# A change to a kernel

A Trainium2 kernel in raw Bass. Each change is traced through the code before it is run; then its result is given, and at the end why.

## The inputs

From the reference program:

~~~python
D_MODEL = 1024
BATCH = 1
SEQ = 512
DEPTH = 1
MIX_WIDTH = D_MODEL
MOBA_WIDTH = MIX_WIDTH // 2
MOBA_HEAD_DIM = 64
MOBA_HEADS = MOBA_WIDTH // MOBA_HEAD_DIM
MOBA_BLOCK = 256
MOBA_TOPK = 3
QUERY_CHUNK = 128
GDN_WIDTH = MIX_WIDTH - MOBA_WIDTH
GDN_HEAD_DIM = 128
GDN_HEADS = GDN_WIDTH // GDN_HEAD_DIM
GDN_CONV = 4
GDN_CHUNK = 64
IN_SPLITS = (MOBA_WIDTH,) * 4 + (GDN_WIDTH,) * 4 + (GDN_HEADS, GDN_HEADS)
IN_WIDTH = sum(IN_SPLITS)
RMS_EPS = 1e-6
NEG_INF = -1e30
A_HEADS = 4
A_DK = 128
A_DV = 128
A_CHUNK = 64
A_QK_W = A_HEADS * A_DK
A_V_W = A_HEADS * A_DV
B_HEADS = 8
B_KV_GROUPS = 2
B_HPG = B_HEADS // B_KV_GROUPS
B_HEAD_DIM = 64
B_Q_W = B_HEADS * B_HEAD_DIM
B_KV_W = B_KV_GROUPS * B_HEAD_DIM
CMP_LEN = 32
CMP_STRIDE = 16
CMP_HIDDEN = 256
SEL_LEN = 64
SEL_TOPK = 16
WINDOW = 512
Q_BLOCK = 128
FORCE_SCORE = 1e4
NEG = -1e30
ROPE_THETA = 500000.0
ROT_DIM = B_HEAD_DIM // 4
D_FF = 4 * D_MODEL
EPS = 1e-6
N_IN = int(sum(IN_SIZES))
def setup_inputs(seed=0):
    out = dict(first_inputs(seed))
    for name, value in second_inputs(seed + 1).items():
        if name != "x":
            out[name + "_2"] = value
    return out
def setup_inputs(seed=0):
    import zlib
    import numpy as np
    out = dict(_drawn_inputs(seed))
    spreads = {}
    factors = {'norm1_g_2': 5.4,
     'lb_param_2': 2.814,
     'hgrn_norm_g_2': 8.0,
     'cmp_pe_k_2': 8.0,
     'cmp_pe_v_2': 38.128,
     'cmp_w1_k_2': 2.87,
     'cmp_w2_k_2': 2.875,
     'norm2_g_2': 14.184,
     'final_g_2': 7.791}
    for name, (base, spread) in spreads.items():
        noise = np.random.default_rng([zlib.crc32(name.encode()), seed]).standard_normal(out[name].shape)
        drawn = base * np.exp(spread * noise) if base else spread * noise
        out[name] = __import__('jax').numpy.asarray(drawn.astype(out[name].dtype))
    for name, factor in factors.items():
        out[name] = (out[name] * factor).astype(out[name].dtype)
    return out
~~~

## The kernel

This version passes the check below. Parts that the changes do not touch are left out, as marked.

~~~python
from contextlib import ExitStack
import numpy as np
import concourse.bass as bass
from concourse import mybir
F32 = mybir.dt.float32
F32R = mybir.dt.float32r
I32 = mybir.dt.int32
ALU = mybir.AluOpType
ACT = mybir.ActivationFunctionType
AX = mybir.AxisListType.X
P = 128
T = 512
NT = T // P
# ... lines 14 to 19 left out
HG, DG = 4, 128
# ... lines 21 to 69 left out
CONST_COLS, N_CONST = _columns(
    [("ident", P), ("tri", P), ("ones", P), ("future", P), ("rope_swap", P)]
# ... lines 72 to 74 left out
PARAM_COLS, N_PARAM = _columns(
    [("norm_pre", KD), ("norm1", KD), ("norm2", KD), ("conv", 48), ("gdn_norm", 1), ("hgrn_norm", 1),
     ("lb", 8), ("a_log", HG), ("dt_bias", HG)])
def constant_table():
    c = np.zeros((P, N_CONST), np.float32)
    def put(name, value):
        a, b = CONST_COLS[name]
        c[:, a:b] = value
    row, col = np.arange(P)[:, None], np.arange(P)[None, :]
    put("ident", row == col)
    put("tri", row <= col)
    put("ones", 1.0)
    put("future", np.where(col >= row, 0.0, -BIG))
    swap = np.zeros((P, P), np.float32)
    for g in (0, DH):
        for d in range(8):
            swap[g + d + 8, g + d] = -1.0
            swap[g + d, g + d + 8] = 1.0
    put("rope_swap", swap)
    in_block, block_col = row % DH, np.arange(DH)[None, :]
    put("ident_blocks", in_block == block_col)
    for s in LEVELS[:6]:
        put(f"level{s}", (block_col // (2 * s) == in_block // (2 * s)) & (block_col // s % 2 == 1)
            & (in_block // s % 2 == 0))
    dist = row + (T - P) - np.arange(T)[None, :]
    put("alibi", np.where(dist >= 0, 0.5 * dist, BIG))
    put("causal", np.where(dist >= 0, 0.0, BIG))
    t = np.arange(NT)[None, :, None] * P + np.arange(P)[:, None, None]
    cc = np.arange(CMP_C)[None, None, :]
    seen = (16 * cc + 31 <= t) & (cc < N_CMP)
    put("cmp_hide", np.where(seen, 0.0, BIG).reshape(P, -1))
    put("cmp_keep", seen.reshape(P, -1))
    inv = (500000.0 ** (-np.arange(0, 16, 2) / 16)).astype(np.float32)
    d = np.arange(P) % DH
    put("inv_freq", np.where(d < 16, inv[d % 8], 0.0)[:, None])
    return c
def slab_units(w):
    k, n = w.shape
    w = np.pad(w, ((0, 0), (0, NC - n))) if n < NC else w
    return w.reshape(k // (2 * P), 2, P, NC).transpose(0, 2, 1, 3).reshape(-1, P, 2 * NC)
def by_partition(v):
    return v.reshape(-1, P).T
def two_blocks(nc, units, consts, params, x, w_ba, norm_post, final_g, positions, pe_kv, w1_kv, w2_kv, out):
    ctx = ExitStack()
    base = (nc.sbuf_base + 31) // 32 * 32
    KB = 1024
    def sb(name, shape, dtype, at):
        return nc.alloc_sbuf_tensor_at(name, shape, dtype, offset=base + int(at * KB))
    with ctx:
        def sem(name):
# ... lines 125 to 130 stand in the diff
        w_hi = sb("w_hi", [P, PARTS, 2, NC], F32R, 32)
        w_lo = sb("w_lo", [P, PARTS, 2, NC], F32R, 40)
        X = sb("residual", [P, NT, D], F32, 48)
        ht_hi = sb("ht_hi", [P, KD, T], F32R, 64)
        ht_lo = sb("ht_lo", [P, KD, T], F32R, 80)
        def const(name):
            a, b = CONST_COLS[name]
            return C[:, a:b]
        def param(name, k=0, n=1):
            a = PARAM_COLS[name][0] + k
            return PAR[:, a:a + n]
        ident = const("ident")
        PB = sb("feature_major", [P, 20, T], F32, 96)
        PA = sb("token_major", [P, 3, NT, NC], F32, 136)
        V1, Z1, DZ = PA[:, 0], PA[:, 1], PA[:, 2]
        xn = sb("normalized", [P, NT, D], F32, 160)
        wba = sb("w_ba_sb", [P, KD, 8], F32, 176)
        wba_hi = sb("w_ba_hi", [P, KD, P], F32R, 177)
        wba_lo = sb("w_ba_lo", [P, KD, P], F32R, 181)
        ba_row = sb("ba_row", [P, T], F32, 185)
        conv4 = sb("conv_sum", [P, 4, T], F32, 188)
        diag = sb("rstd_diagonal", [P, T], F32, 204)
        KM = sb("gdn_k_tok", [P, HG, NT, DG], F32, 160)
        VM = sb("gdn_v_tok", [P, HG, NT, DG], F32, 168)
        GO = sb("gdn_out", [P, NT, HG, DG], F32, 112)
        g_names = ("KT", "TG", "IB", "EG", "DEC", "AT", "INT", "QD", "KBG", "KDEC", "VB", "U", "TI", "S")
        G = {n: sb(f"gdn_{n}", [P, HG, DG], F32, 176 + 2 * i) for i, n in enumerate(g_names)}
        sq = sb("gdn_squares", [P, 4, NT, DG], F32, 196)
        G["VN"] = sb("gdn_new_values", [P, HG, DG], F32, 204)
        G["WN"] = G["DEC"]
        g_first = {"MA0": "TG", "MA1": "IB", "XS": "EG", "TB": "TI"}
        g_second = {"UB": "IB", "CROSS": "EG", "AB": "TI"}
# ... lines 163 to 168 stand in the diff
        q_st1 = [sb("q_split_1_even", [P, 2, T], F32R, 128), sb("q_split_1_odd", [P, 2, T], F32R, 132)]
        pr1 = sb("probs", [P, 4, T], F32, 180)
        pt1 = sb("probs_t", [P, 2, T], F32, 188)
        alibi = [sb("alibi_even", [P, T], F32, 176), sb("alibi_odd", [P, T], F32, 200)]
        mixed = sb("mixed", [P, NT, D], F32, 96)
        post_w = sb("norm_post_sb", [P, D], F32, 196)
        acc = [nc.alloc_psum_tensor(f"acc{b}", [P, NC], F32) for b in range(4)]
        aux = [nc.alloc_psum_tensor(f"aux{b}", [P, NC], F32) for b in range(4)]
        consts_in, ident_in, params_in = sem("consts_in"), sem("ident_in"), sem("params_in")
        diag_ready, row_summed, row_ready = sem("diag_ready"), sem("row_summed"), sem("row_ready")
        x_in = [sem(f"x_in{q}") for q in range(4)]
        wait_passed = sem("wait_passed")
        small_in = sem("small_in")
        raw_in = [sem(f"raw_in{j}") for j in range(RING)]
        hi_split = sem("hi_split")
        w_split = sem("w_split")
        unit_used = sem("unit_used")
        acc_ready = [sem(f"acc_ready{b}") for b in range(3)]
        acc_out = [sem(f"acc_out{b}") for b in range(4)]
        dve = sem("dve_step")
        flipped = sem("flipped")
        flip_hi = sem("flip_hi")
        flip_lo = sem("flip_lo")
        stored = sem("stored")
        class Steps:
            def __init__(self, eng, semaphore):
                self.eng, self.sem, self.at, self.made = eng, semaphore, 0, 0
            def __call__(self, instruction):
                self.at = self.at + 1
                self.made += 1
                instruction.then_inc(self.sem, 1)
                self.eng.wait_ge(self.sem, self.at)
            def loop(self, count, per, first=0):
                start = self.at
                with self.eng.Fori(first, first + count) as i:
                    self.at = i * per + (start - first * per)
                    before = self.made
                    yield i
                    assert self.made - before == per, (self.made - before, per)
                self.at = start + count * per
# ... lines 209 to 215 left out
        def weight_piece(pe, unit, j, b, k0, hi, lo, slab, first, last, tokens_out, halves=(0, 1)):
# ... lines 217 to 221 left out
            for kk in halves:
                k = k0 + kk
                cols = slice(b * P, (b + 1) * P)
# ... lines 225 to 260 left out
        def flip_chunk(pe, source, k, n):
# ... lines 262 to 264 left out
            for t in range(NT):
                done = nc.tensor.transpose(aux[k % 4][:, t * P:(t + 1) * P], source(t, k), ident)
# ... lines 267 to 276 left out
        def opening_slab(pe, unit, slab, tokens_out, count, chunk_ready, rows):
# ... lines 278 to 291 left out
            nc.tensor.matmul(aux[0][:], const("ones"), diag[:], start=True, stop=True).then_inc(row_summed, 1)
# ... lines 293 to 295 left out
                act.wait_ge(flipped, count + k + 1)
                nc.scalar.activation(hi[:, k], aux[k % 4][:], ACT.Copy, scale=weight(k)).then_inc(flip_hi, 1)
        def flip_lo_chunk(eng, hi, lo, k, count, weight):
            eng.wait_ge(flip_hi, count + k + 1)
            nc.vector.scalar_tensor_tensor(out=lo[:, k], in0=aux[k % 4][:], scalar=weight(k),
                                           in1=hi[:, k].bitcast(F32), op0=ALU.mult,
                                           op1=ALU.subtract).then_inc(flip_lo, 1)
        def flip_lo_part(eng, hi, lo, chunks, count, weight):
            for k in range(chunks):
                flip_lo_chunk(eng, hi, lo, k, count, weight)
        FLIP1, FLIP_MIXED = 0, KD
        FLIP2 = FLIP_MIXED + KD
        FLIP_A, FLIP_B = FLIP2 + KD, FLIP2 + KD + 4
        FLIP3 = FLIP_B + 4
        def rsqrt(step, v, y, t):
            step(nc.vector.tensor_scalar(y.bitcast(I32), v.bitcast(I32), -0.5, float(0x5f3759df),
                                         ALU.mult, ALU.add))
            for _ in range(3):
                step(nc.vector.scalar_tensor_tensor(out=t, in0=y, scalar=-0.5, in1=y,
                                                    op0=ALU.mult, op1=ALU.mult))
                step(nc.vector.tensor_tensor(t, t, v, ALU.mult))
                step(nc.vector.scalar_tensor_tensor(out=y, in0=t, scalar=1.5, in1=y,
                                                    op0=ALU.add, op1=ALU.mult))
        def rstd_diagonal(step):
            for t in range(NT):
                done = nc.vector.tensor_scalar(diag[:, t * P:(t + 1) * P], ident, rstd[:, t:t + 1], None, ALU.mult)
                if t < NT - 1:
                    step(done)
            done.then_inc(diag_ready, 1)
        def rstd_row(eng, rows):
            eng.wait_ge(row_summed, rows + 1)
            nc.vector.tensor_copy(R[:], aux[0][:]).then_inc(row_ready, 1)
            eng.wait_ge(row_ready, rows + 1)
        def small(a, n):
            return SMALL[:, a:a + n]
        ff_scale = small(348, 4)
        ss, rstd, tmp4 = small(0, 4), small(4, 4), small(8, 4)
# ... lines 333 to 338 stand in the diff
        q_staged = sem("q_staged")
        scored = sem("scored")
        biased = sem("biased")
        probs = sem("probs_ready")
        probs_flipped = sem("probs_flipped")
        probs_out = sem("probs_out")
        weighed = sem("weighed")
        values_used = sem("values_used")
        STEPS = H1 * NT
        MOBA, SELECTED, WINDOW = 0, STEPS, 2 * STEPS
        class Banks:
            def __init__(self, scores, flips, values, pr, pt):
                self.scores, self.flips, self.values = scores, flips, values
                self.pr, self.pt, self.ring = pr, pt, len(scores)
                self.lag = max(1, self.ring - 2)
        def attention_on_tensor(pe, first, steps, B, score, values, fill):
            def scores(n):
                if n >= steps:
                    return
                t = n % NT
                if n % 8 == 0:
                    pe.wait_ge(q_staged, first // 8 + n // 8 + 1)
                if n >= B.ring:
                    pe.wait_ge(biased, first + n - B.ring + 1)
                w = (t + 1) * P
                score(n, B.scores[n % B.ring][:, :w], slice(t * P, (t + 1) * P), w).then_inc(scored, 1)
            def flip(n):
                pe.wait_ge(probs, first + n + 1)
                if n >= len(B.flips):
                    pe.wait_ge(probs_out, first + n - len(B.flips) + 1)
                for j in range(n % NT + 1):
                    done = nc.tensor.transpose(B.flips[n % len(B.flips)][:, j * P:(j + 1) * P],
                                               B.pr[:, n % B.ring, j * P:(j + 1) * P], ident)
                done.then_inc(probs_flipped, 1)
            def weigh(n):
                t = n % NT
                pe.wait_ge(probs_out, first + n + 1)
# ... lines 376 to 409 left out
        def attention_on_vector(eng, first, steps, B, step, stage, parts, opened, bias, gate, result, beside):
            def staged(pair, part):
                done = stage(pair, part)
                if part < parts - 1:
# ... lines 414 to 438 left out
            for part in range(opened, parts):
                staged(0, part)
# ... lines 441 to 451 left out
        names = ("x_squares ba_split ba_product ba_row_out ba_flipped ba_tanh ba_in ba_exps "
                 "sp_log conv_done conv_silu k_split_1 go_rs_ready go_scaled g_flip g_copy g_square g_reduced gate_sums "
                 "gate_cols gate_exps gate_done tg_ready row_sums qk_ready e_ready dec_in dec_ready u0 "
                 "t0 t0_out masked merged x_ready x_out tx_ready solved wt_ready wn_out vn_ready vn_out "
                 "o_ready o_out o_square z_silu mixed_squares post_done go_done ").split()
        on = {n: sem(n) for n in names}
        def as_heads(bank):
            return bank[:].rearrange("p (h t) -> p h t", h=HG)
        def as_blocks(bank, rows=slice(0, P)):
            return bank[rows, 0:HG * DH].rearrange("p (h t) -> p h t", h=HG)
        def tile_of(buf, first, n):
            return buf[:, first:first + HG, bass.ts(n, P)]
        def heads(column):
            return column.rearrange("p (t h) -> p t h", h=HG)
        def spread(column, n):
            return column.unsqueeze(2).to_broadcast([P, HG, n])
        def each_head(table):
            return table.unsqueeze(1).to_broadcast([P, HG, table.shape[1]])
# ... lines 470 to 474 left out
        OA = sb("hgrn_out", [P, NT, HG, DG], F32, 152)
        hn = ("B", "E", "KD0", "KD1", "KT0", "KT1", "QL0", "QL1", "KL0", "KL1", "KTM", "AM", "SS", "SQ")
        HB = {n: sb(f"hgrn_{n}", [P, T], F32, 160 + 2 * i) for i, n in enumerate(hn)}
        LF = sb("hgrn_log_f", [P, HG, T], F32, 144)
# ... lines 479 to 511 left out
        last_y = [small(352 + t, 1) for t in range(NT)]
        c1, c2, h_ss, h_rs = small(16, 4), small(20, 4), small(32, 16), small(48, 16)
        neg_c1, decs = small(28, 4), (small(24, 4), small(12, 4))
        mn16, sm16 = small(64, 16), small(80, 16)
# ... lines 516 to 534 left out
        def rotate(pe, bank, ch):
            nc.tensor.matmul(bank[:], const("rope_swap"), PB2[:, ch], start=True, stop=True)\
                .then_inc(on["rot_ready"], 1)
        def hgrn_head_on_tensor(pe, h, fill):
            KD, KT, QL, KL = (HB[f"{n}{h % 2}"] for n in ("KD", "KT", "QL", "KL"))
# ... lines 540 to 545 left out
            for t in range(NT):
                done = nc.tensor.transpose(aux[0][:, t * P:(t + 1) * P], KL[:, t * P:(t + 1) * P], ident)
# ... lines 548 to 581 left out
        def pe_second(pe):
            pe.wait_ge(flip_hi, FLIP2 - 2)
            pe.wait_ge(flip_lo, FLIP2 - 2)
            for t in range(NT):
                pe.wait_ge(on["post_done"], t + 1)
                for k in range(2):
                    done = nc.tensor.transpose(aux[k][:, t * P:(t + 1) * P], residual_chunk(t, k), ident)
# ... lines 589 to 610 left out
            nc.tensor.matmul(aux[0][:], const("ones"), diag[:], start=True, stop=True).then_inc(row_summed, 1)
# ... lines 612 to 616 left out
            for h in range(HG):
# ... lines 618 to 666 left out
            for a in range(2):
                pe.wait_ge(on["c_probs"], a + 1)
                for t in range(2):
                    for g in range(2):
                        done = nc.tensor.transpose(aux[2 + a][:, (2 * t + g) * P:(2 * t + g + 1) * P],
                                                   pc[:, 2 * a + t, 4 * g:4 * g + 4], ident)
# ... lines 673 to 758 left out
        def act_second(act):
# ... lines 760 to 780 left out
            for h in range(HG):
# ... lines 782 to 795 left out
            for h in range(HG):
                hgrn_head_on_scalar(act, h)
                if h + 2 < HG:
# ... lines 799 to 840 left out
            for a in range(2):
                half = slice(2 * a, 2 * a + 2)
                act.wait_ge(on["c_shift"], a + 1)
                nc.scalar.activation(pc[:, half], lc[:, half], ACT.Exp).then_inc(on["c_exp"], 1)
            for a in range(2):
                half = slice(2 * a, 2 * a + 2)
# ... lines 847 to 884 left out
            nc.scalar.activation(small(364, 1), rstd[:, 0:1], ACT.Sqrt, scale=0.0)
# ... lines 886 to 904 left out
        def dve_second(eng, step):
# ... lines 906 to 910 left out
            def rotary_tables():
# ... lines 912 to 914 left out
                step(V.tensor_scalar(ang, turns, const("inv_freq"), None, ALU.mult))
                for s, quarter in ((0, 0.25), (1, 0.0)):
# ... lines 917 to 921 left out
                    for part in TWO_PI_PARTS[1:]:
                        step(V.scalar_tensor_tensor(out=red, in0=turns, scalar=-float(part), in1=red,
# ... lines 924 to 941 left out
            V.tensor_tensor(c1, param("lb", 0, 4), param("lb", 4, 4), ALU.subtract).then_inc(on["lb_in"], 1)
# ... lines 943 to 963 left out
            def hgrn_gates_on_vector(h):
                B, E, KD, KT, QL, KL = HB["B"], HB["E"], *(HB[f"{n}{h % 2}"] for n in ("KD", "KT", "QL", "KL"))
# ... lines 966 to 975 left out
                V.tensor_tensor(KT[:].rearrange("p (n s) -> p n s", s=CHUNKS),
                                b8[:, :, CHUNKS - 1:CHUNKS].to_broadcast([P, T // CHUNKS, CHUNKS]), b8,
                                ALU.subtract).then_inc(on["h_tail"], 1)
# ... lines 979 to 988 left out
                end = slice(CHUNKS - 1, CHUNKS)
# ... lines 990 to 996 left out
            def hgrn_head_on_vector(h):
                one, dec = slice(h, h + 1), decs[h % 2]
# ... lines 999 to 1003 left out
                mask = const("tri").bitcast(I32)
# ... lines 1005 to 1022 left out
            for h in range(HG):
                hgrn_head_on_vector(h)
                if h + 2 < HG:
# ... lines 1026 to 1040 left out
            eng.wait_ge(on["h_summed"], HG + 1)
            step(V.tensor_scalar(h_ss, h_ss, 1.0 / DG, EPS, ALU.mult, ALU.add))
            rsqrt(step, h_ss, h_rs, t32[:, 0:16])
            halves_of = (slice(0, DH), slice(DH, P))
            for g in range(2):
                step(V.tensor_copy(ks2[halves_of[g], :, g], PB2[halves_of[g], 13:15]))
            for g in range(2):
                V.tensor_tensor(ks2[halves_of[1 - g], :, g], PB2[halves_of[g], 13:15],
                                ks2[halves_of[g], :, g].bitcast(F32), ALU.subtract).then_inc(on["k_split_2"], 1)
# ... lines 1050 to 1062 left out
            for t in range(NT):
                step(V.tensor_tensor(OA[:, t], OA[:, t], spread(h_rs[:, t * HG:(t + 1) * HG], DG), ALU.mult))
# ... lines 1065 to 1083 left out
            for g in range(2):
                rows = slice(g * DH, (g + 1) * DH)
                step(V.tensor_copy(kcz[rows, g], aux[2][rows, g * CMP_C:(g + 1) * CMP_C]))
            for h in range(4):
                rows = slice(h * CMP_C, (h + 1) * CMP_C)
# ... lines 1089 to 1094 left out
            def tables_of(name, a):
                table = const(name)[:, 2 * a * CMP_C:2 * (a + 1) * CMP_C].rearrange("p (t c) -> p t c", t=2)
                return table.unsqueeze(2).to_broadcast([P, 2, 8, CMP_C])
            def per_row(column):
                return column.rearrange("p (t h) -> p t h", t=2)
            def each_column(column):
                return per_row(column).unsqueeze(3).to_broadcast([P, 2, 8, CMP_C])
            for a in range(2):
                half = slice(2 * a, 2 * a + 2)
# ... lines 1104 to 1109 left out
                V.tensor_tensor(lc[:, half], each_column(mn16), lc[:, half], ALU.subtract)\
                    .then_inc(on["c_shift"], 1)
            for a in range(2):
                half = slice(2 * a, 2 * a + 2)
# ... lines 1114 to 1121 left out
            def branch_stage(pair, part):
                g, q, both = part % 2, PB2[:, 8 + pair % 4], q_st2[pair % 2]
                own, other = halves_of[g], halves_of[1 - g]
                if part < 2:
                    return V.tensor_scalar(both[own, g], q[own], -DH ** -0.5, None, ALU.mult)
                return V.scalar_tensor_tensor(out=both[other, g], in0=q[own], scalar=-DH ** -0.5,
                                              in1=both[own, g].bitcast(F32), op0=ALU.mult, op1=ALU.subtract)
            for part in range(3):
                step(branch_stage(0, part))
# ... lines 1131 to 1139 left out
            def banks_beside(n):
                for p in range(pieces_by(n - 3), pieces_by(n - 2)):
                    slab, at = divmod(p, 16)
                    half, part = divmod(p - 48, 8)
                    if slab < 3 and at >= 12:
                        scale_gate(slab + 1, at - 12, *((gate_a, 4), (gate_b, 0), (gate_b, 4))[slab])
                    elif half >= 0 and part >= 4:
                        branch_a_out(half, part - 4)
# ... lines 1148 to 1156 left out
            attention_on_vector(eng, SELECTED, 2 * STEPS, branch_banks, step,
                                branch_stage, 4, 4, lambda n: const("causal"), branch_gate, branch_result, banks_beside)
            eng.wait_ge(on["gate_tanh"], 4)
            flip_lo_part(eng, yb_hi, yb_lo, 4, FLIP_B, lambda k: 1.0)
            def merged_lo(s, b):
                eng.wait_ge(on["mt_hi_s"], s * 4 + (b + 1))
                V.scalar_tensor_tensor(out=mt_lo[:, s * 4 + b], in0=gate_b[:, s * 4 + b], scalar=0.5,
                                       in1=mt_hi[:, s * 4 + b].bitcast(F32), op0=ALU.mult,
                                       op1=ALU.subtract).then_inc(on["mt_lo_s"], 1)
# ... lines 1166 to 1191 left out
            for f in range(FF_HALVES):
                with eng.Fori(0, FF1_SLABS) as i:
# ... lines 1194 to 1196 left out
                    for b in range(4):
                        eng.wait_ge(on["ffhi_s"], f * 16 + i * 4 + (b + 1))
                        V.tensor_tensor(ff_lo[:, i * 4 + b], ff_s[:, b], ff_hi[:, i * 4 + b].bitcast(F32),
                                        ALU.subtract).then_inc(on["fflo_s"], 1)
# ... lines 1201 to 1209 left out
            new = slice(NC, D)
# ... lines 1211 to 1239 left out
        def _(sp):
            rows = x.rearrange("(t p) d -> p t d", p=P)
            def columns_in(q):
                cols = slice(q * 2 * P, (q + 1) * 2 * P)
# ... lines 1244 to 1274 left out
        def _(pool):
            def split(unit, i, j, reused, pieces):
# ... lines 1277 to 1283 left out
                if pieces == 1:
                    done = nc.gpsimd.tensor_tensor(w_lo[:, slot], raw[:, j], w_hi[:, slot].bitcast(F32), ALU.subtract)
                else:
                    for kk in range(2):
                        for first in (0, NC // 2):
                            cols = slice(first, first + NC // 2)
                            done = nc.gpsimd.tensor_tensor(w_lo[:, slot, kk, cols], raw[:, j, kk, cols],
                                                           w_hi[:, slot, kk, cols].bitcast(F32), ALU.subtract)
                done.then_inc(w_split, 1)
            def after_mid_norm():
                pool.wait_ge(on["post_done"], NT)
            def beside_attention():
                for head in range(H1 - 2):
                    bias = alibi[head % 2]
                    pool.wait_ge(biased, MOBA + NT * (head + 1))
                    nc.gpsimd.tensor_scalar(bias[:], bias[:], 0.25, None, ALU.mult).then_inc(alibi_scaled, 1)
                    t = head - 2
                    if t >= 0:
                        if t == 0:
                            pool.wait_ge(on["go_rs_ready"], 1)
                            pool.wait_ge(on["z_silu"], 1)
                        nc.gpsimd.tensor_tensor(GO[:, t], GO[:, t], spread(go_rs[:, t * HG:(t + 1) * HG], DG),
                                                ALU.mult).then_inc(on["go_scaled"], 1)
                        pool.wait_ge(on["go_scaled"], t + 1)
                        nc.gpsimd.tensor_tensor(DZ[:, t], DZ[:, t], GO[:, t].rearrange("p h d -> p (h d)"),
                                                ALU.mult).then_inc(on["go_done"], 1)
            for j in range(RING):
                split(j, 0, j, j >= PARTS, 1)
            for first, last, pieces in ((UPS, U_O1, 4), (U_O1, U_O1 + RING, 4), (U_O1 + RING, U_B2, 4), (U_B2, U_B2 + RING, 4),
                                          (U_B2 + RING, U_O2, 4), (U_O2, N_UNITS, 1)):
                with pool.Fori(first // RING, last // RING) as i:
                    for j in range(RING):
                        if first == U_O1 and j == PARTS:
                            beside_attention()
                        if first == U_B2 and j == 1:
                            after_mid_norm()
                        split(i * RING + j, i, j, True, pieces)
        def delta_tile_on_tensor(pe, n, fill):
            def per_head(bank, left, right, start=True, stop=True):
                for h in range(HG):
# ... lines 1324 to 1331 stand in the diff
            per_head(aux[3], lambda h: G["KT"][:, h],
                     lambda h: PB[:, h, bass.ts(n, P)]).then_inc(on["qk_ready"], 1)
            fill(5)
            pe.wait_ge(on["u0"], n + 1)
            def per_block(bank, left, right):
                for h in range(HG):
                    for rows in blocks:
                        done = nc.tensor.matmul(bank[rows, h * DH:(h + 1) * DH], left[rows, h], right[rows, h],
                                                start=True, stop=True)
                return done
            upper, lower = blocks
            for h in range(HG):
                for rows in blocks:
                    done = nc.tensor.matmul(aux[0][rows, h * DH:(h + 1) * DH], G["UB"][rows, h], ident[rows, rows],
                                            start=True, stop=True)
            done.then_inc(on["t0"], 1)
            fill(1)
            pe.wait_ge(on["t0_out"], n + 1)
            for m in range(5):
                pe.wait_ge(on["masked"], n * 5 + m + 1)
                if m:
                    pe.wait_ge(on["merged"], n * 10 + 2 * m - 1)
                per_block(aux[1], G[f"MA{(m + 1) % 2}"], G["TB"]).then_inc(on["x_ready"], 1)
                fill(0.5)
                pe.wait_ge(on["x_out"], n * 6 + m + 1)
                if m:
                    pe.wait_ge(on["merged"], n * 10 + 2 * m)
                per_block(aux[2], G["UB"], G["XS"]).then_inc(on["tx_ready"], 1)
                per_block(aux[3], G["XS"], G["UB"]).then_inc(on["tx_ready"], 1)
                fill(0.5)
            pe.wait_ge(on["merged"], n * 10 + 9)
            for h in range(HG):
                done = nc.tensor.matmul(aux[1][lower, h * DH:(h + 1) * DH], G["CROSS"][upper, h], G["TB"][upper, h],
                                        start=True, stop=True)
            done.then_inc(on["x_ready"], 1)
            fill(0.5)
            pe.wait_ge(on["x_out"], n * 6 + 6)
            pe.wait_ge(on["merged"], n * 10 + 10)
            for h in range(HG):
# ... lines 1371 to 1378 left out
            for h in range(HG):
# ... lines 1380 to 1386 left out
            for h in range(HG):
# ... lines 1388 to 1393 left out
        def _(pe):
# ... lines 1395 to 1403 left out
            def flip_convolved(first, last):
                for n in range(first, last):
# ... lines 1406 to 1408 left out
                    for t in range(NT):
                        done = nc.tensor.transpose(aux[n % 2][:, t * P:(t + 1) * P],
                                                   PB[:, n, t * P:(t + 1) * P], ident)
# ... lines 1412 to 1421 left out
            for t in range(NT):
                done = nc.tensor.transpose(aux[3][:, t * 8:(t + 1) * 8], ba_row[0:8, t * P:(t + 1) * P],
                                           ident[0:8, 0:8])
# ... lines 1425 to 1428 left out
            nc.tensor.matmul(aux[2][:, 0:16], const("tri"), gcol, start=True, stop=True)
            nc.tensor.matmul(aux[2][:, 16:32], const("ones"), gcol, start=True,
# ... lines 1431 to 1457 left out
        def delta_tile_on_scalar(act, n, beside_root):
            act.wait_ge(on["row_sums"], n + 1)
            nc.scalar.activation(G["EG"][:], aux[0][:], ACT.Exp).then_inc(on["e_ready"], 1)
# ... lines 1461 to 1465 left out
            for m in range(6):
                rows = slice(0, P) if m < 5 else blocks[1]
# ... lines 1468 to 1474 left out
        def _(act):
# ... lines 1476 to 1520 left out
            nc.scalar.activation(nega, param("a_log", 0, HG), ACT.Exp).then_inc(on["ba_tanh"], 1)
# ... lines 1522 to 1560 left out
            nc.scalar.activation(small(364, 1), rstd[:, 0:1], ACT.Exp, scale=0.0)
# ... lines 1562 to 1566 left out
            nc.scalar.activation(small(364, 1), rstd[:, 0:1], ACT.Sqrt, scale=0.0)
# ... lines 1568 to 1580 left out
        def _(eng):
# ... lines 1582 to 1605 left out
            V.tensor_tensor(wba_lo[:, :, 0:8], wba[:], wba_hi[:, :, 0:8].bitcast(F32),
                            ALU.subtract).then_inc(on["ba_split"], 1)
            sums = ssq.rearrange("p (s t h) -> p s t h", s=2, h=HG)
# ... lines 1609 to 1623 left out
                V.scalar_tensor_tensor(out=conv4[:, b, 3:], in0=src[:, :T - 3], scalar=taps[:, 0:1],
                                       in1=conv4[:, b, 3:], op0=ALU.mult,
                                       op1=ALU.add).then_inc(on["conv_done"], 1)
            def sum_squares(n):
                eng.wait_ge(on["g_copy"] if n < 4 else on["g_square"], n + 1 if n < 4 else n - 3)
                V.tensor_reduce(sums[:, n // 4, :, n % 4], sq[:, n % 4], AX, ALU.add).then_inc(on["g_reduced"], 1)
            for i in step.loop(2, 12):
                projected(i)
                for b in range(4):
                    convolve(i, b)
            projected(2)
            convolve(2, 0)
            sum_squares(0)
            sum_squares(1)
            convolve(2, 1)
            sum_squares(2)
            sum_squares(3)
            convolve(2, 2)
            convolve(2, 3)
            sum_squares(4)
            sum_squares(5)
            eng.wait_ge(on["ba_flipped"], 1)
            bv = ba.rearrange("p (t c) -> p t c", c=8)
            step(V.tensor_tensor(bv, aux[3][:, 0:32].rearrange("p (t c) -> p t c", c=8),
                                 rstd.unsqueeze(2).to_broadcast([P, NT, 8]), ALU.mult))
            step(V.tensor_tensor(bv[:, :, 4:8], bv[:, :, 4:8],
                                 param("dt_bias", 0, HG).unsqueeze(1).to_broadcast([P, NT, HG]), ALU.add))
            V.scalar_tensor_tensor(out=heads(t32[:, 0:16]), in0=bv[:, :, 4:8], scalar=-1.0, in1=bv[:, :, 4:8],
                                   op0=ALU.mult, op1=ALU.max).then_inc(on["ba_in"], 1)
            eng.wait_ge(on["sp_log"], 1)
            eng.wait_ge(on["ba_tanh"], 2)
            step(V.tensor_scalar(beta, beta, 0.5, 0.5, ALU.mult, ALU.add))
            step(V.scalar_tensor_tensor(out=heads(gcol), in0=bv[:, :, 4:8], scalar=0.0,
                                        in1=heads(t32[:, 16:32]), op0=ALU.max, op1=ALU.add))
            V.scalar_tensor_tensor(out=heads(gcol), in0=heads(gcol), scalar=-1.0,
                                   in1=nega.unsqueeze(1).to_broadcast([P, NT, HG]), op0=ALU.mult,
# ... lines 1660 to 1668 stand in the diff
            eng.wait_ge(on["g_reduced"], 9)
            step(V.tensor_scalar(ssq, ssq, EPS, None, ALU.add))
            rsqrt(step, ssq, rkq, small(272, 32))
# ... lines 1672 to 1677 stand in the diff
            step(V.tensor_tensor(c_kbg, c_bk, eg, ALU.mult))
            step(V.tensor_copy(t32, aux[2][:, 0:32]))
            V.tensor_tensor(dl, t32[:, 16:32], t32[:, 0:16], ALU.subtract).then_inc(on["gate_done"], 1)
            eng.wait_ge(on["gate_exps"], 3)
            step(V.tensor_tensor(c_kdec, rk, dl, ALU.mult))
            step(V.memset(G["S"][:], 0.0))
            step(V.memset(G["U"][:], 0.0))
            def delta_tile_on_vector(n, beside, after_solved, last):
                four = bass.ts(n, HG)
                eng.wait_ge(on["qk_ready"], n + 1)
                eng.wait_ge(on["e_ready"], n + 1)
                row_decay = aux[0][:].rearrange("p (h t) -> p h t", h=HG)
                step(V.tensor_tensor(G["DEC"][:], row_decay, spread(gc_col[:, four], P), ALU.subtract))
                V.tensor_tensor(G["DEC"][:], G["DEC"][:], each_head(const("future")),
                                ALU.add).then_inc(on["dec_in"], 1)
                step(V.tensor_tensor(G["QD"][:], tile_of(PB, 0, n), G["EG"][:], ALU.mult))
                eng.wait_ge(on["dec_ready"], n + 1)
                step(V.tensor_tensor(G["DEC"][:], G["DEC"][:], spread(rk[:, four], P), ALU.mult))
                step(V.tensor_tensor(G["AT"][:], as_heads(aux[2]), G["DEC"][:], ALU.mult))
                gain = as_heads(aux[1])
                upper, lower = blocks
                for rows in blocks:
                    step(V.tensor_tensor(G["AB"][rows], gain[rows, :, rows], G["AT"][rows, :, rows], ALU.mult))
                step(V.tensor_tensor(G["MA0"][:], G["AB"][:], each_head(const("level1")), ALU.mult))
                V.tensor_tensor(G["UB"][:], each_head(const("ident_blocks")), G["MA0"][:],
                                ALU.subtract).then_inc(on["u0"], 1)
                def mask_level(m):
                    V.tensor_tensor(G[f"MA{(m + 1) % 2}"][:], G["AB"][:], each_head(const(f"level{LEVELS[m + 1]}")),
                                    ALU.mult).then_inc(on["masked"], 1)
                step(V.tensor_tensor(G["CROSS"][upper], gain[upper, :, lower], G["AT"][upper, :, lower], ALU.mult))
                step(V.tensor_tensor(G["INT"][:], as_heads(aux[3]), G["DEC"][:], ALU.mult))
                mask_level(0)
                eng.wait_ge(on["u0"], n + 1)
                mask_level(1)
                eng.wait_ge(on["t0_out"], n + 1)
                for m in range(5):
                    eng.wait_ge(on["tx_ready"], n * 11 + 2 * m + 1)
                    V.tensor_tensor(G["TB"][:], G["TB"][:], as_blocks(aux[2]), ALU.subtract).then_inc(on["merged"], 1)
                    eng.wait_ge(on["tx_ready"], n * 11 + 2 * m + 2)
                    if m < 4:
                        V.tensor_tensor(G["UB"][:], G["UB"][:], as_blocks(aux[3]),
                                        ALU.subtract).then_inc(on["merged"], 1)
                    else:
                        step(V.tensor_tensor(G["U"][lower, :, lower], G["UB"][lower], as_blocks(aux[3], lower),
                                             ALU.subtract))
                        V.tensor_tensor(G["U"][upper, :, upper], G["UB"][upper], as_blocks(aux[3], upper),
                                        ALU.subtract).then_inc(on["merged"], 1)
                    if m < 3:
                        mask_level(m + 2)
                    if m == 0:
                        step(V.tensor_tensor(G["KBG"][:], KM[:, :, n], spread(c_kbg[:, four], DG), ALU.mult))
                    if m == 1:
                        step(V.tensor_tensor(G["KDEC"][:], KM[:, :, n], spread(c_kdec[:, four], DG), ALU.mult))
                    if m == 2:
                        step(V.tensor_tensor(G["VB"][:], VM[:, :, n], spread(beta[:, four], DG), ALU.mult))
                    beside(m)
                eng.wait_ge(on["tx_ready"], n * 11 + 11)
                V.tensor_scalar(G["U"][upper, :, lower], as_blocks(aux[3], upper), -1.0, None,
                                ALU.mult).then_inc(on["solved"], 1)
                after_solved(n)
                eng.wait_ge(on["o_ready"], n + 1)
                if not last:
                    step(V.tensor_tensor(G["S"][:], G["S"][:], spread(egl[:, four], DG), ALU.mult))
                    step(V.tensor_tensor(G["S"][:], G["S"][:], as_heads(aux[3]), ALU.add))
                V.tensor_tensor(GO[:, n], as_heads(aux[2]), spread(c_rq[:, four], DG),
                                ALU.mult).then_inc(on["o_out"], 1)
                if not last:
                    squares_summed(n, four)
            def squares_summed(n, four):
                eng.wait_ge(on["o_square"], n + 1)
                step(V.tensor_reduce(go_ss[:, four], G["AT"][:], AX, ALU.add))
            own_rows = (slice(0, DH), slice(DH, P))
            def round_keys(m):
                if m < 4:
                    step(V.tensor_tensor(PB[:, 16 + m], PB[:, 16 + m], R[:], ALU.mult))
                    for g in range(2):
                        step(V.tensor_copy(ks1[own_rows[g], m, g], PB[own_rows[g], 16 + m]))
            def rest_of_keys(m):
                for g in range(2):
                    rest = V.tensor_tensor(ks1[own_rows[1 - g], m, g], PB[own_rows[g], 16 + m],
                                           ks1[own_rows[g], m, g].bitcast(F32), ALU.subtract)
                    if g == 0:
                        step(rest)
                rest.then_inc(on["k_split_1"], 1)
            def moba_stage(pair, part):
                q, both = PB[:, 12 + pair], q_st1[pair % 2]
                if part == 0:
                    return V.scalar_tensor_tensor(out=q, in0=q, scalar=-DH ** -0.5, in1=R[:],
                                                  op0=ALU.mult, op1=ALU.mult)
                g = (part - 1) % 2
                own, other = own_rows[g], own_rows[1 - g]
# ... lines 1769 to 1775 stand in the diff
            def open_attention(n):
                for m in range(4):
                    rest_of_keys(m)
                eng.wait_ge(on["k_split_1"], 4)
                for part in range(4):
                    step(moba_stage(0, part))
                moba_stage(0, 4).then_inc(q_staged, 1)
                step(V.tensor_copy(alibi[0][:], const("alibi")))
                step(V.tensor_scalar(alibi[1][:], const("alibi"), 0.5, None, ALU.mult))
            delta_tile_on_vector(NT - 1, round_keys, open_attention, True)
            def moba_bias(n):
                head = n // NT
                if head >= 2 and n % NT == 0:
                    eng.wait_ge(alibi_scaled, head - 1)
                return alibi[head % 2]
            def beside(n):
                if n == 2:
                    squares_summed(NT - 1, slice((NT - 1) * HG, NT * HG))
                if n == 3:
                    eng.wait_ge(on["z_silu"], 2)
                if n == 5:
                    step(V.tensor_scalar(go_ss, go_ss, 1.0 / DG, EPS, ALU.mult, ALU.add))
                    rsqrt(step, go_ss, go_rs, t32[:, 0:16])
                    eng.sem_inc(on["go_rs_ready"], 1)
            attention_on_vector(eng, MOBA, STEPS, moba_banks, step, moba_stage, 5, 5, moba_bias, None,
                                lambda n: Z1[:, n % NT, n // NT * DH:(n // NT + 1) * DH], beside)
            flip_lo_part(eng, ht_hi, ht_lo, KD, FLIP_MIXED, lambda k: param("gdn_norm") if k >= 4 else 1.0)
            eng.wait_ge(post_in, 16)
            step(V.memset(eps_col, EPS))
            for b in range(4):
                eng.wait_ge(on["mixed_squares"], b + 1)
                if b == 3:
                    step(V.tensor_scalar(half_ss[:, 0:4], half_ss[:, 0:4], 1.0 / D, EPS, ALU.mult, ALU.add))
                V.tensor_tensor(mixed[:, b, 0:NC], acc[b][:], post_w[:, 0:NC], ALU.mult).then_inc(acc_out[b], 1)
            def residual_part(t, first, last):
                V.scalar_tensor_tensor(out=X[:, t, first:last], in0=mixed[:, t, first:last], scalar=rstd[:, t:t + 1],
# ... lines 1812 to 1827 left out
def kernel(**inputs):
# ... lines 1829 to 1845 left out
    for f in range(FF_HALVES):
        half = slice(f * FF // 2, (f + 1) * FF // 2)
# ... lines 1848 to 1886 left out
~~~

## The check

Each version is built for the chip and then run in the instruction-level simulator with its race detector on. The run must end, and the outputs must be finite and agree with the reference within bounds. A version can fail by a data race, a semaphore race, a deadlock, NaN or inf, wrong values, a read of memory that it has not written, or a refusal by the build. The simulator fills memory that was never written with NaN and refuses most reads of bytes that still belong to an earlier tile. The race detector takes semaphore waits and drains, with what follows from them, as order. Queue order serves between TensorE's matmuls and transposes, except in the row-tile case below; on another engine it does not order a compute instruction's write after an earlier compute instruction's read, whatever the distance. It also counts as data races, when nothing orders them, two engines on one PSUM bank and 32-partition quadrant, reads included; two matmuls from different row tiles of one tiling mode into one bank and quadrant; and two Pool instructions in which different Q7 cores both read or both write the same 16 partitions, the cores being counted from each operand's start partition. A wait on an engine's compute instruction covers its earlier compute instructions. Most reads of SBUF or PSUM bytes last written under another tensor's name are refused, padding included.

## Change 1, to the kernel above

~~~diff
--- before.py
+++ after.py
@@ -125,6 +125,7 @@
             return ctx.enter_context(nc.semaphore(name))
         C = sb("consts_sb", [P, N_CONST], F32, 0)
         R = sb("rstd_row", [P, T], F32, 11.5)
+        ones_r = sb("ones_rounded", [P, P], F32R, 10.5)
         PAR = sb("params_sb", [P, N_PARAM], F32, 14)
         SMALL = sb("small", [P, 384], F32, 14.5)
         raw = sb("w_raw", [P, RING, 2, NC], F32, 16)
@@ -163,6 +164,8 @@
         for of_half, at in ((g_first, 0), (g_second, 1)):
             for n, home in of_half.items():
                 G[n] = sb(f"gdn_{n}", [P, HG, DH], F32, 176 + 2 * g_names.index(home) + at)
+        for n, home in (("TG_HI", "TG"), ("TG_LO", "EG"), ("IB_HI", "IB"), ("IB_LO", "TI")):
+            G[n] = sb(f"gdn_{n}", [P, HG, DG], F32R, 176 + 2 * g_names.index(home))
         blocks = (slice(0, DH), slice(DH, P))
         ks1 = sb("k_split", [P, 4, 2, T], F32R, 96)
         kt1 = sb("k_turned", [P, 4, 2, T], F32R, 160)
@@ -333,6 +336,8 @@
         beta, gcol, ba, rkq, ssq = small(16, 16), small(32, 16), small(48, 32), small(80, 32), small(112, 32)
         eg, egl, dl, c_bk = small(144, 16), small(160, 16), small(176, 16), small(192, 16)
         c_kbg, c_kdec, c_rq = small(208, 16), small(224, 16), small(240, 16)
+        split_r = sb("split_columns", [P, 32], F32R, 14.5 + 48 * 4 / KB)
+        split_high, split_low = split_r[:].bitcast(F32), small(112, 32)
         half_ss, eps_col, deviation = small(340, 8), small(365, 1), small(366, 4)
         go_ss, go_rs, t32, nega = small(272, 16), small(288, 16), small(304, 32), small(336, 4)
         nmin, psum_, rs8 = small(0, 16), small(48, 16), small(80, 16)
@@ -1324,8 +1329,10 @@
                     done = nc.tensor.matmul(bank[:, h * P:(h + 1) * P], left(h), right(h), start=start, stop=stop)
                 return done
             pe.wait_ge(on["tg_ready"], n + 1)
-            nc.tensor.matmul(aux[0][:], const("ones"), G["TG"][:], start=True, stop=True)
-            nc.tensor.matmul(aux[1][:], const("ones"), G["IB"][:], start=True, stop=True).then_inc(on["row_sums"], 1)
+            nc.tensor.matmul(aux[0][:], ones_r[:], G["TG_HI"][:], start=True, stop=False)
+            nc.tensor.matmul(aux[0][:], ones_r[:], G["TG_LO"][:], start=False, stop=True)
+            nc.tensor.matmul(aux[1][:], ones_r[:], G["IB_HI"][:], start=True, stop=False)
+            nc.tensor.matmul(aux[1][:], ones_r[:], G["IB_LO"][:], start=False, stop=True).then_inc(on["row_sums"], 1)
             fill(1)
             pe.wait_ge(on["o_out"], n + 1)
             per_head(aux[2], lambda h: G["KT"][:, h], lambda h: G["KT"][:, h])
@@ -1660,9 +1667,12 @@
                                    op1=ALU.mult).then_inc(on["gate_sums"], 1)
             def prepare_tile(n):
                 four = bass.ts(n, HG)
-                step(V.tensor_tensor(G["TG"][:], each_head(const("tri")), spread(gcol[:, four], P), ALU.mult))
+                for part, column in (("HI", split_high[:, 0:16]), ("LO", split_low[:, 0:16])):
+                    step(V.tensor_tensor(G["TG_" + part][:], each_head(const("tri")), spread(column[:, four], P),
+                                         ALU.mult))
                 step(V.tensor_copy(G["KT"][:], tile_of(PB, 4, n)))
-                V.tensor_tensor(G["IB"][:], each_head(ident), spread(c_bk[:, four], P),
+                step(V.tensor_tensor(G["IB_HI"][:], each_head(ident), spread(split_high[:, 16:32][:, four], P), ALU.mult))
+                V.tensor_tensor(G["IB_LO"][:], each_head(ident), spread(split_low[:, 16:32][:, four], P),
                                 ALU.mult).then_inc(on["tg_ready"], 1)
             sum_squares(6)
             sum_squares(7)
@@ -1672,6 +1682,11 @@
             rq, rk = rkq[:, 0:16], rkq[:, 16:32]
             step(V.tensor_tensor(c_bk, beta, rk, ALU.mult))
             gc_col = t32[:, 0:16]
+            step(V.tensor_copy(ones_r[:], const("ones")))
+            for k, column in enumerate((gcol, c_bk)):
+                part = slice(16 * k, 16 * k + 16)
+                step(V.tensor_copy(split_r[:, part], column))
+                step(V.tensor_tensor(split_low[:, part], column, split_high[:, part], ALU.subtract))
             prepare_tile(0)
             step(V.tensor_scalar(c_rq, rq, DG ** -0.5, None, ALU.mult))
             eng.wait_ge(on["gate_exps"], 2)
@@ -1769,7 +1784,7 @@
                 if part < 3:
                     return V.tensor_copy(both[own, g], q[own])
                 return V.tensor_tensor(both[other, g], q[own], both[own, g].bitcast(F32), ALU.subtract)
-            for n in step.loop(NT - 1, 18):
+            for n in step.loop(NT - 1, 20):
                 delta_tile_on_vector(n, lambda m: None, lambda n: prepare_tile(n + 1), False)
             for b in range(4):
                 eng.wait_ge(acc_out[b], SLAB_Q1 + 2)
~~~

### Trace

1. The hunks in order.
- Allocation: `ones_r`, [128,128] F32R, at 10.5 KB.
- Aliases: `TG_HI` on TG, `TG_LO` on EG, `IB_HI` on IB, `IB_LO` on TI; each is F32R and 2 KB.
- Columns: `split_r` [P,32] F32R at 14.5 KB + 192 B, and `split_low = small(112, 32)`.
- TensorE: two F32 matmuls into aux[0] and aux[1] become four F32R matmuls, and `row_sums` moves to the fourth.
- `prepare_tile`: five vector writes replace three.
- Setup: `ones_r` and the column splits are written before `prepare_tile(0)`.
- Loop: `step.loop(NT - 1, 18)` becomes 20.

2. Does `ones_r` fit between its neighbours? The named constants take 5*128 = 640 columns, 64 for `ident_blocks`, 6*64 = 384 for the levels, 1024 for `alibi` and `causal`, 2*4*32 = 256 for the compression tables, and 1. That is 2369 columns, or 9476 B. `ones_r` occupies bytes 10752 to 11264, and `R` starts at 11776. Nothing printed lies between. Some allocations are left out, so only the printed ones can be cleared.

3. Where does `split_r` fall? 14.5 KB is 14848 and adding 192 gives 15040, which is SMALL column 48. Its 32 columns are exactly `ba = small(48, 32)`. Is `ba` still live? ScalarE's tanh of it is covered by `eng.wait_ge(on["ba_tanh"], 2)`, and `sp_log` is also waited for. VectorE's last printed reads of `bv` are the two `gcol` instructions. Later `step` waits cover those, because a wait on a VectorE instruction covers earlier ones. The write after them is ordered. The start is a multiple of four, as the Trainium skill's SBUF page asks for a 4-byte operand.

4. Is `ssq`, the home of `split_low`, finished? `rsqrt(step, ssq, rkq, small(272, 32))` reads it in stepped instructions, so it is free when the last one has been waited for. `split_low` covers columns 112 to 143, `eg` starts at 144 and `c_bk` at 192. The new writes touch neither `rkq` (80 to 111) nor `eg`, which ScalarE writes around this time.

5. Names of the split bytes. `step(V.tensor_copy(split_r[:, part], column))` writes under `split_r`, and `split_high` is its bitcast, so the read carries the same name. `split_low` is written and read under SMALL. The later `psum_ = small(48, 16)` and `h_rs` are SMALL names over the split bytes. `h_rs` is written by `rsqrt` before its printed read. `prepare_tile(3)`, run from the loop's n=2, is the last reader of `split_r`, before attention starts. `psum_`'s lines are left out, but a running sum there would already have met `ba`'s values.

6. Source of the first split: `gcol` is written with only a `gate_sums` increment. Is it complete when copied? The `rsqrt` steps come after it on VectorE and wait on later VectorE increments, which cover it. `c_bk` is itself stepped. `const("ones")` was already read by the TensorE matmul incrementing `row_summed`, which VectorE waited for in `rstd_row`; the constant has landed.

7. Bytes of the new aliases: TG_HI is 178 to 180 KB, IB_HI 180 to 182, TG_LO 182 to 184, IB_LO 200 to 202. For tile 0, TG_LO lies over `wba_lo` (181 to 185) and IB_LO over `sq[:, 2]` (196+4 KB). `wba_lo` is read by TensorE for the ba product, before the transpose behind `ba_flipped`, which VectorE waited for. `sq[:, 2]` is last reduced by `sum_squares(6)`, and `eng.wait_ge(on["g_reduced"], 9)` follows. ScalarE's writes to it precede that reduction through `g_square`. Both homes are free. The ninth increment lies in left-out code; the base version used the same wait.

8. Reuse across tiles is the sharper question: does `prepare_tile(n+1)` overwrite XS, CROSS, TB or AB while they are read? It runs in `after_solved(n)`, after `eng.wait_ge(on["tx_ready"], n * 11 + 11)`. For n=0 the threshold is 11, for n=1 it is 22, for n=2 it is 33.
- TensorE reads CROSS and TB for the sixth `x_ready`, which precedes the eleventh `tx_ready` in its queue.
- ScalarE's sixth XS write is ordered by `pe.wait_ge(on["x_out"], n * 6 + 6)` before that increment.
- VectorE's last AB read is `mask_level(3)` at m=2, followed by stepped VB and later waits. Its TB update at m=4 is followed by the stepped U update.
- VectorE reads EG for QD inside a `step`.

Two readers could remain, in the left-out U, W, V and output matmuls. What is printed of their inputs includes U, KBG, VB, KDEC, QD, INT, VN, WN and S, at other homes. No printed reader of these homes remains.

9. Opposite direction: does tile n+1 overwrite its new operands before TensorE has read them? ScalarE writes all of EG over TG_LO only after `act.wait_ge(on["row_sums"], n + 1)`. That increment is on the fourth matmul and covers the first three. VectorE writes AB over IB_LO, MA0 over TG_HI and UB over IB_HI after waiting for `qk_ready`, which TensorE raises later still. ScalarE's TB write comes after `t0`. All are ordered.

10. Name changes on each trip: all four new operands are written over their full 2 KB before `tg_ready`. EG is then fully written before QD reads it. AB is written in both row blocks, CROSS is written and read on the printed `upper` rows, XS is refilled before each product, and TB is filled before `t0_out`. No stale name reaches a printed read.

11. Does `tg_ready` cover everything? TG_HI, TG_LO, KT and IB_HI are stepped; IB_LO carries `tg_ready`. `ones_r` and the splits are stepped before tile 0. The increment remains one per tile: 1, 2, 3, 4. Step count: the old `prepare_tile` stepped TG and KT (2), the new one steps two TG parts, KT and IB_HI (4). 18 + 2 = 20 meets `assert self.made - before == per`. Tile 0's preparation lies outside the loop, and the last tile prepares none.

12. PSUM. For aux[0] the high product has `start=True, stop=False` and the low one `start=False, stop=True`; aux[1] is alike. Each covers 128 partitions and 512 columns, the whole bank. By the Trainium skill's PSUM page, the first clears the bits and sets them where it writes, so the second adds. No second group opens in that bank between them. The output is 512 FP32 per partition, exactly one bank. The waits that protect the banks' previous readers are as before.

13. Legality and value. Both operands of each matmul are F32R, written as F32R by VectorE, as `ks1` already is. Multiplying a rounded high by 0 or 1 stays exact, and 1.0 is exact in `ones_r`. Only the low part is rounded again, so the row sum of `gcol` and the broadcast of `c_bk` keep nearly FP32 accuracy. `DEC` subtracts `gc_col` from the row sum; the remaining error is that of the rounded low part, far below what an exponential would magnify. `four` slices 16 columns in groups of four on both halves: tile 3 takes columns 12 to 15 of `[:, 16:32]`, which are 28 to 31, in bounds.

14. Last tile and after: `alibi_odd` (200 to 202 KB) overwrites IB_LO in `open_attention(3)`, and `pr1` (180 to 188) covers TG_LO. Tile 3's `row_sums` precedes the `qk_ready` that VectorE waited for much earlier. These are closed.

15. No printed line yields a fault. The riskiest new access is IB_LO and TG_LO for tile n+1 over TB/AB and XS/CROSS of tile n; `eng.wait_ge(on["tx_ready"], n * 11 + 11)` closes it. What remains is left-out allocation near 10.5 KB and unseen reads of the EG or TI homes. The forecast is that the version passes.

Verdict before the run: it passes the check (chance of passing: 86 in 100).

### Result

The version passed the check. It also gave the right result on a Trainium2 chip.

## Why change 1 passed

A near version read memory that it had not written, or went out of bounds:

~~~text
RuntimeError: Attempt to read data for sbuf tensor ones_rounded_51 (id: 8) accessed memory that's potentially conflicting with
  - consts_sb_49 (line 122, 
~~~

From that version to this one:

~~~diff
--- before.py
+++ after.py
@@ -126,5 +126,5 @@
         C = sb("consts_sb", [P, N_CONST], F32, 0)
         R = sb("rstd_row", [P, T], F32, 11.5)
-        ones_r = sb("ones_rounded", [P, P], F32R, CONST_COLS["ones"][0] * 4 / KB)
+        ones_r = sb("ones_rounded", [P, P], F32R, 10.5)
         PAR = sb("params_sb", [P, N_PARAM], F32, 14)
         SMALL = sb("small", [P, 384], F32, 14.5)
@@ -1683,4 +1683,5 @@
             step(V.tensor_tensor(c_bk, beta, rk, ALU.mult))
             gc_col = t32[:, 0:16]
+            step(V.tensor_copy(ones_r[:], const("ones")))
             for k, column in enumerate((gcol, c_bk)):
                 part = slice(16 * k, 16 * k + 16)
~~~

The easiest place to break is the ownership of the bytes behind `ones_r`. The first of the four new row-sum matmuls reads `ones_r[:]`. The check refuses most reads of bytes last written under another tensor's name.

In the near version `ones_r` sat at `CONST_COLS["ones"][0] * 4 / KB`, on the `ones` columns of the constants, and nothing wrote it under its own name. The run stopped on a read of `ones_rounded_51`, "potentially conflicting with" `consts_sb_49`. The message names no instruction; likely it is that matmul.

Here two lines differ. The address is 10.5 KB, byte 10752, past the 9476 bytes counted for the constants and ending at 11264, below `R` at 11776. `step(V.tensor_copy(ones_r[:], const("ones")))` writes all 128 columns as F32R, and the step is waited for before `prepare_tile(0)`. The increment `tg_ready` then carries that order to TensorE.

The deciding rule is the check's, and the message shows it. The near version on a chip: not run. This version passed the simulator and separately gave the right result on the chip.

`split_r` also lies over another name, but `step(V.tensor_copy(split_r[:, part], column))` writes it before `split_high` is read.

The trace in hindsight. The forecast was right. Steps 2, 6 and 11 decided it: free bytes, a landed source, and a stepped write of `ones_r` before tile 0.

Step 8 is false in "VectorE's last AB read is `mask_level(3)` at m=2": the call is `mask_level(m + 2)`, so at m=2 it is `mask_level(4)`. The stepped VB still follows it, so the ordering holds.

Step 3 is false in "the two `gcol` instructions": only the first takes `bv[:, :, 4:8]`, and the second reads `gcol` and `nega`. That first one is stepped, so the write over `ba` is still ordered after it.

Step 5 omits `mn16`, `small(64, 16)`, which also lies over the split bytes.

Left-out lines carried part of step 2 (other allocations), step 5 (`psum_`), step 7 (the ninth `g_reduced`), step 8 (the eleventh `tx_ready`, further readers) and step 9 (the TB write after `t0`). The result settles these doubts for the run made.

To carry over. When a new tensor name with a rounded dtype is given to an operand that already exists under another name, check that an instruction writes all its bytes under the new name, and is waited for, before the first read.
